# A change to a kernel

A Trainium2 kernel in Tile. Each change is traced through the code before it is run; then its result is given, and at the end why.

## The inputs

From the reference program:

~~~python
D_MODEL = 1024
BATCH = 1
SEQ = 512
DEPTH = 2
N_MIXERS = 4
RMS_EPS = 1e-6
LN_EPS = 1e-5
NEG_INF = -1e30
BIG = 1e9
D_FF = -(-8 * D_MODEL // (3 * 256)) * 256
CONV_WIDTH = 31
NSA_HEAD_DIM = 64
NSA_HEADS = D_MODEL // NSA_HEAD_DIM
NSA_KV_GROUPS = 4
NSA_CMP_BLOCK = 32
NSA_CMP_STRIDE = 16
NSA_SLC_BLOCK = 64
NSA_TOP_N = 16
NSA_LOCAL_BLOCKS = 2
NSA_WINDOW = 512
NSA_Q_CHUNK = 32
NSA_PROJ = NSA_HEADS * NSA_HEAD_DIM + 6 * NSA_KV_GROUPS * NSA_HEAD_DIM + 3 * NSA_HEADS
ROPE_THETA = 500000.0
ROPE_DIMS = NSA_HEAD_DIM // 4
S5_GROUP = 16
S5_STATE = 64
S5_N_GROUPS = D_MODEL // S5_GROUP
POOL_WINDOWS = (2, 4, 8, 16)
POOL_GROUP = D_MODEL // len(POOL_WINDOWS)
kernel_name = 'hybrid_conv_nsa_s5_pool_trunk'
~~~

The reference program's inputs, by name, type and shape:

~~~text
x: float32 [1, 512, 1024]
positions: int32 [512]
norm_mix: float32 [2, 1024]
norm_ffn: float32 [2, 1024]
ffn_w_in: float32 [2, 1024, 5632]
ffn_w_out: float32 [2, 2816, 1024]
conv_w_in: float32 [1, 1024, 2048]
conv_b_in: float32 [1, 2048]
conv_w_dw: float32 [1, 31, 1024]
conv_b_dw: float32 [1, 1024]
conv_ln_g: float32 [1, 1024]
conv_ln_b: float32 [1, 1024]
conv_w_out: float32 [1, 1024, 1024]
nsa_w_in: float32 [1, 1024, 2608]
nsa_q_gain: float32 [1, 64]
nsa_k_gain: float32 [1, 3, 64]
nsa_cmp_pos: float32 [1, 2, 32, 64]
nsa_cmp_w1: float32 [1, 2, 2048, 64]
nsa_cmp_b1: float32 [1, 2, 64]
nsa_cmp_w2: float32 [1, 2, 64, 64]
nsa_w_out: float32 [1, 1024, 1024]
s5_lam_re: float32 [0, 64, 64]
s5_lam_im: float32 [0, 64, 64]
s5_log_step: float32 [0, 64]
s5_b_re: float32 [0, 64, 64, 16]
s5_b_im: float32 [0, 64, 64, 16]
s5_c_re: float32 [0, 64, 16, 64]
s5_c_im: float32 [0, 64, 16, 64]
s5_d: float32 [0, 1024]
s5_w_glu: float32 [0, 1024, 2048]
s5_b_glu: float32 [0, 2048]
pool_w: float32 [0, 4, 256, 256]
pool_scale: float32 [0, 1024]
~~~

## The kernel

This version passes the check below. Parts that the changes do not touch are left out, as marked.

~~~python
import math
from contextlib import ExitStack
import numpy as np
import concourse.bass as bass
import concourse.tile as tile
from concourse import mybir
from concourse._compat import with_exitstack
F32 = mybir.dt.float32
F32R = mybir.dt.float32r
BF16 = mybir.dt.bfloat16
I32 = mybir.dt.int32
AF = mybir.ActivationFunctionType
ALU = mybir.AluOpType
AX = mybir.AxisListType
PSUM = bass.MemoryType.PSUM
P = 128
T = 512
D = 1024
NK = 8
# ... lines 20 to 30 left out
VW = 448
# ... lines 32 to 42 left out
N_MASK = 0
N_VM = 128
N_SEL = N_VM + 256
N_E = N_SEL + 72
NNSA = N_E + 768
DVE_CONV = (0, 1, 4)
POOL_CONV = (2, 3)
PE_CONV = (5, 6, 7)
BAND_BUFS = 3
ACT_BANDS = 3
def _two_pi_pieces():
    rest, out = 2.0 * math.pi, []
    for _ in range(4):
# ... lines 56 to 58 left out
        out.append(piece)
        rest -= piece
    out.append(float(np.float32(rest)))
    return out
@with_exitstack
def trunk(ctx: ExitStack, tc: tile.TileContext, A, out):
    nc = tc.nc
    ctx.enter_context(tc.manual_schedule())
    cst = ctx.enter_context(tc.tile_pool(name="cst", bufs=1))
    xp = ctx.enter_context(tc.tile_pool(name="xp", bufs=1))
    wp = ctx.enter_context(tc.tile_pool(name="wp", bufs=3))
    tp = ctx.enter_context(tc.tile_pool(name="tp", bufs=2))
    hx = [ExitStack()]
    hps = [hx[0].enter_context(tc.tile_pool(name="hp", bufs=1))]
    cnt = [0]
    def nm(s):
        cnt[0] += 1
        return f"{s}_{cnt[0]}"
    units = []
    def add(name, i, cols):
        units.append((A[name][i], cols))
# ... lines 80 to 104 left out
        add("nw_v3", i, 840)
        if i % 2:
            add("nw_v2", i // 2, 560)
# ... lines 108 to 114 stand in the diff
            return
        ap, cols = units[i]
# ... lines 117 to 139 stand in the diff
    nc.sync.dma_start(vec, A["vec"])
    x = [xp.tile([P, T], F32, tag=f"x{m}", name=f"x{m}") for m in range(NK)]
    for m in range(NK):
        nc.sync.dma_start(x[m], A["xT"][m])
        if m < 3:
            w_dma(m)
    wdw = cst.tile([P, NK * TAPS], F32, name="wdw")
    nc.gpsimd.dma_start(wdw, A["wdw"])
    cc = cst.tile([P, NCST], F32, name="cc")
    nc.gpsimd.dma_start(cc, A["cc"])
# ... lines 150 to 158 left out
    def mm3(ps, wh, wl, xh, xl, first, last):
        nc.tensor.matmul(ps, wh, xh, start=first, stop=False)
        nc.tensor.matmul(ps, wh, xl, start=False, stop=False)
        nc.tensor.matmul(ps, wl, xh, start=False, stop=last)
# ... lines 163 to 178 left out
    hh, hl = [None] * NK, [None] * NK
    def split_x(m, gcol):
        hh[m] = hps[0].tile([P, T], F32R, tag=f"hh{m}", name=nm(f"hh{m}"))
        hl[m] = hps[0].tile([P, T], F32R, tag=f"hl{m}", name=nm(f"hl{m}"))
        g = v(gcol + m)
        nc.scalar.activation(hh[m], x[m], AF.Copy, scale=g)
        nc.vector.scalar_tensor_tensor(hl[m], x[m], g, hh[m], ALU.mult, ALU.subtract)
    def sum_x(m, acc, eng=None):
        if m == 0:
            nc.scalar.activation(acc, x[m], AF.Square)
        else:
            sq = tp.tile([P, T], F32, tag="sq", name=nm("sq"))
            nc.scalar.activation(sq, x[m], AF.Square)
            (eng or nc.gpsimd).tensor_tensor(acc, acc, sq, ALU.add)
# ... lines 193 to 198 left out
        ps = pool.tile([P, T], F32, tag=tag, name=nm("ssq"))
# ... lines 200 to 204 left out
    def norm_b(r, pool, tag):
        ps2 = pool.tile([P, T], F32, tag=tag, name=nm("rbc"))
        for t in range(4):
            nc.tensor.matmul(ps2[:, t * P:(t + 1) * P], r[:, t:t + 1].to_broadcast([P, P]), ident,
                             start=True, stop=True)
# ... lines 210 to 234 stand in the diff
        with ExitStack() as cx:
            cp = cx.enter_context(tc.tile_pool(name="cp", bufs=1, side="right"))
            ct = cx.enter_context(tc.tile_pool(name="ct", bufs=2, side="right"))
            px = ExitStack()
            pm = px.enter_context(tc.tile_pool(name="pm", bufs=5, space=PSUM))
            pc = px.enter_context(tc.tile_pool(name="pc", bufs=2, space=PSUM))
            pa = px.enter_context(tc.tile_pool(name="pa", bufs=1, space=PSUM))
            u = [cp.tile([P, 32 + T], F32, tag=f"u{i}", name=f"u{i}") for i in range(NK)]
            for i in range(NK):
                nc.gpsimd.memset(u[i][:, :32], 0.0)
            vch = [t[:, 32:] for t in u]
            vt = [None] * NK
            npe = len(PE_CONV)
            wtab = cp.tile([P, npe, 2, 32], F32, name="wtab")
            nc.gpsimd.dma_start(wtab, A["wtab"])
            i64 = cp.tile([P, 64], F32, name="i64")
            nc.gpsimd.dma_start(i64, A["i64"])
            wth = cp.tile([P, npe, 2, 32], F32R, name="wth")
            wtl = cp.tile([P, npe, 2, 32], F32R, name="wtl")
            band = {}
            def make_band(n, eng):
                j, g = divmod(n, 2)
                b = []
                for s, w in ((0, wth), (1, wtl)):
                    t = cp.tile([P, 32, 64], F32R, tag=f"bd{s}", bufs=BAND_BUFS, name=f"bd{j}{g}{s}")
# ... lines 260 to 264 left out
            pss = [pm.tile([P, T], F32, tag="pm", name=nm("pp")) for _ in range(4)]
# ... lines 266 to 281 left out
                gr = ct.tile([P, T], F32, tag="A", bufs=3, name=f"gr{i}")
# ... lines 283 to 294 left out
            taps = []
            def conv_dve(chs, then):
                cs = {}
                def first(i):
                    def f():
                        cs[i] = pc.tile([P, T], F32, tag="pc", name=f"cv{i}")
                        nc.vector.tensor_scalar(cs[i], u[i][:, 2:2 + T], wtap(i, 0), v(V_BDW + i),
                                                ALU.mult, ALU.add)
                    return f
                def tap(i, j):
                    def f():
                        nc.vector.scalar_tensor_tensor(cs[i], u[i][:, 2 + j:2 + j + T], wtap(i, j), cs[i],
                                                       ALU.mult, ALU.add)
                        if j == TAPS - 1:
                            vt[i] = cs[i]
                            then(i)
                    return f
                taps.extend(first(i) for i in chs)
                taps.extend(tap(i, j) for j in range(1, TAPS) for i in chs)
            def fill(us):
                while us > 0.34 and taps:
                    taps.pop(0)()
                    us -= 0.68
            def conv_pool(i):
                c = cp.tile([P, T], F32, tag=f"cq{i}", name=f"cq{i}")
                nc.gpsimd.tensor_scalar(c, u[i][:, 2:2 + T], wtap(i, 0), v(V_BDW + i), ALU.mult, ALU.add)
                def part(j0, j1):
                    for j in range(j0, j1):
                        t = ct.tile([P, T], F32, tag="ptap", bufs=3, name=nm("ptap"))
                        nc.scalar.activation(t, u[i][:, 2 + j:2 + j + T], AF.Copy, scale=wtap(i, j))
# ... lines 325 to 328 left out
            def conv_pe_load(j, i):
                ups = []
                for g in range(2):
                    f = cp.tile([P, 272], F32, tag=f"uf{g}", bufs=2, name=f"uf{i}{g}")
                    nc.gpsimd.memset(f[:, :16], 0.0)
# ... lines 334 to 346 stand in the diff
                    uh, ul = ups[g]
                    for s in range(16):
                        a = slice(16 - s, 272 - s)
# ... lines 350 to 355 stand in the diff
                ce = ct.tile([P, 2, 256], F32, tag="B", bufs=3, name=f"ce{i}")
                for g in range(2):
                    nc.scalar.activation(ce[:, g, :], ps[:, g, :], AF.Identity, bias=v(V_BDW2 + 2 * i + g))
                c = cp.tile([P, 2, 256], F32, tag=f"c{j}", name=f"c{i}")
                for g in range(2):
                    for par in range(2):
                        nc.sync.dma_start(c[g * 64:g * 64 + 64, par, :], ce[par * 64:par * 64 + 64, g, :])
                vt[i] = c
            sh, st = {}, {}
            def ln_shift(chs):
                ps = pa.tile([P, T], F32, tag="pa", name="shift")
                for n, i in enumerate(chs):
                    nc.tensor.matmul(ps, onesb, vt[i], start=n == 0, stop=n == len(chs) - 1)
                s = ct.tile([P, T], F32, tag="s", name="s", bufs=1)
                nc.scalar.activation(s, ps, AF.Copy, scale=float(D / (128 * len(chs))))
                sh["s"] = s
            def ln_stat(i, first, last):
                if first:
                    st["m"] = pm.tile([P, T], F32, tag="pm", name="lnm")
                    st["q"] = pm.tile([P, T], F32, tag="pm", name="lnq")
                s = sh["s"]
                if i in PE_CONV:
                    nc.vector.tensor_tensor(vch[i].rearrange("p (t two) -> p two t", two=2), vt[i],
                                            s.rearrange("p (t two) -> p two t", two=2), ALU.subtract)
                else:
                    nc.vector.tensor_tensor(vch[i], vt[i], s, ALU.subtract)
                sq = ct.tile([P, T], F32, tag="A", bufs=3, name=f"lsq{i}")
                nc.scalar.activation(sq, vch[i], AF.Square)
                nc.tensor.matmul(st["m"], onesb, vch[i], start=first, stop=last)
                nc.tensor.matmul(st["q"], onesb, sq, start=first, stop=last)
            def keep(i):
                nc.scalar.activation(vch[i], vt[i], AF.Copy)
                vt[i] = vch[i]
            ups, pend = {}, None
            pool_parts = []
            def pool_run(n):
                while n and pool_parts:
                    part, j0 = pool_parts[0]
                    j1 = min(j0 + n, TAPS)
                    part(j0, j1)
                    n -= j1 - j0
                    if j1 == TAPS:
                        pool_parts.pop(0)
                    else:
                        pool_parts[0] = (part, j1)
            def after_glu(i):
                if i in POOL_CONV:
                    pool_parts.append((conv_pool(i), 1))
                if i in PE_CONV:
                    j = PE_CONV.index(i)
                    ups[j] = conv_pe_load(j, i)
                if i == DVE_CONV[1]:
# ... lines 408 to 454 stand in the diff
            mean = ct.tile([P, T], F32, tag="s", name="mean", bufs=1)
            nc.scalar.activation(mean, st["m"], AF.Copy)
# ... lines 457 to 459 left out
            nc.vector.tensor_tensor(var, st["q"], m2, ALU.subtract)
            nc.vector.tensor_scalar(var, var, 0.0, LN_EPS, ALU.max, ALU.add)
            for i in range(2):
                nc.vector.tensor_tensor(vch[i], vch[i], mean, ALU.subtract)
            rs = rsqrt(ct, var, P, T, "lnr")
# ... lines 465 to 485 stand in the diff
                nc.vector.tensor_tensor(x[m], x[m], ps, ALU.add)
                finish_x(m, V_NF0, acc)
# ... lines 488 to 497 stand in the diff
            def norm_2():
                box["R"] = norm_b(box["r"], pa, "pa")
            pss = proj_start(pm, "pm", hh, hl, {5: norm_1, 7: norm_2})
            R = box["R"]
            ah, al = [], []
            def act(f, pG, pU):
                g = ft.tile([P, T], F32, tag="g", name=nm("g"))
                nc.vector.tensor_tensor(g, pG, R, ALU.mult)
                nc.scalar.activation(g, g, AF.Silu)
                y = ft.tile([P, T], F32, tag="y", name=nm("y"))
                nc.vector.tensor_tensor(y, pU, R, ALU.mult)
                nc.vector.tensor_tensor(y, y, g, ALU.mult)
                h_ = fp.tile([P, T], F32R, tag=f"ah{f}", name=nm("ah"))
                l_ = fp.tile([P, T], F32R, tag=f"al{f}", name=nm("al"))
                nc.scalar.activation(h_, y, AF.Copy)
                nc.vector.tensor_tensor(l_, y, h_, ALU.subtract)
                ah.append(h_)
                al.append(l_)
            act(0, pss[0], pss[1])
            act(1, pss[2], pss[3])
            for f in range(2, NF):
                pG = proj_tile(pm, "pm")
                pU = proj_tile(pm, "pm")
                act(f, pG, pU)
            acc = new_acc() if gnext is not None else None
            for m in range(NK):
                ps = pm.tile([P, T], F32, tag="pm", name=nm("fo"))
# ... lines 525 to 536 left out
    def rope_tables():
        cosT = cst.tile([P, T], F32, name="cosT")
        sinT = cst.tile([P, T], F32, name="sinT")
        pos = tp.tile([P, T], I32, tag="sq", name="pos")
        nc.gpsimd.dma_start(pos, A["positions"].partition_broadcast(P))
        pf = tp.tile([P, T], F32, tag="sq", name="posf")
        n = tp.tile([P, T], F32, tag="sq", name="ropen")
# ... lines 544 to 558 left out
        return cosT, sinT
    def nsa(acc, cosT, sinT, gnext):
# ... lines 561 to 567 stand in the diff
        kst, klo, kcb, vcb = {}, {}, [], {}
# ... lines 569 to 585 stand in the diff
            y = rsqrt(C["p"], a, n, T, "qr", eng)
            yh = C["p"].tile([n, T], F32R, tag="qyh", name=nm("qyh"))
            yl = C["p"].tile([n, T], F32R, tag="qyl", name=nm("qyl"))
            nc.scalar.activation(yh, y, AF.Copy)
            nc.vector.tensor_tensor(yl, y, yh, ALU.subtract)
            return yh, yl
        def qk_norm(C, q, c, n, y, dst, pp, tag):
            bc = pp.tile([P, T], F32, tag=tag, name=nm("bc"))
            nc.tensor.matmul(bc, C["er"][:n, c, :], y[0], start=True, stop=False)
            nc.tensor.matmul(bc, C["er"][:n, c, :], y[1], start=False, stop=True)
            if dst is None:
                nc.vector.tensor_tensor(q, q, bc, ALU.mult)
            else:
# ... lines 599 to 609 stand in the diff
                t = kp.tile([P, 16, P], F32, tag="w1", name=f"w1_{c}{hf}", bufs=2)
                nc.gpsimd.memset(t, 0.0)
                for par in range(2):
# ... lines 613 to 640 stand in the diff
        def seq16(t):
            return t.rearrange("p (n q) -> p n q", q=16)
        def post_1(q, gc):
            sq = kp.tile([P, T], F32, tag="qsq", name=nm("qsq"))
            nc.scalar.activation(sq, q, AF.Square)
            sh_ = kp.tile([P, T], F32R, tag="qsh", name=nm("qsh"), bufs=2)
            sl_ = kp.tile([P, T], F32R, tag="qsl", name=nm("qsl"), bufs=2)
            nc.scalar.activation(sh_, sq, AF.Copy)
            nc.scalar.activation(q, q, AF.Copy, scale=v(gc))
            rot = C["rots"][rot_n[0] % 2]
            rot_n[0] += 1
# ... lines 652 to 661 stand in the diff
            nc.gpsimd.tensor_tensor(t1, rot, sinT, ALU.mult)
            nc.vector.tensor_tensor(q, q, cosT, ALU.mult)
            nc.vector.tensor_tensor(q, q, t1, ALU.add)
        def k_evac(c, ps):
            q = ap_.tile([P, T], F32, tag=f"kst{c}", name=nm("kraw"))
            nc.vector.tensor_tensor(q, ps, R, ALU.mult)
            ks.append(q)
            if c == 0:
                box["k"] = p2.tile([P, T], F32, tag="p2", name="ksq")
            box["kz", c] = post_1(q, V_KG + c // 2)
        def k_post(c):
            post_2(ks[c], box["kz", c], c, 12, box["k"], c == 0, c == 5)
        def q_evac(j, ps):
            q = op.tile([P, T], F32, tag=f"o{j}", name=nm("qraw"))
            nc.vector.tensor_tensor(q, ps, R, ALU.mult)
            oT.append(q)
            box["qz", j] = post_1(q, V_QG)
        def q_post(j):
            g, jj = divmod(j, 4)
            if jj == 0:
                box["q", g] = p2.tile([P, T], F32, tag="p2", name=nm("psq"))
# ... lines 683 to 706 stand in the diff
            pB = p2.tile([P, 2, 32], F32, tag="p2", name=nm("pB"))
            for q in range(16):
                nc.tensor.matmul(pA, w1[c, 0][:, q, :], kr[c][:, :, q, 0:32], start=q == 0, stop=q == 15)
            for q in range(16):
                nc.tensor.matmul(pB, w1[c, 1][:, q, :], kr[c][:, :, q, 2:34], start=q == 0, stop=q == 15)
            hb = kp.tile([P, 2, 32], F32, name=f"hb{c}")
            nc.vector.tensor_copy(hb, pB)
            hid = kp.tile([P, 2, 32], F32, name=f"hid{c}")
            nc.gpsimd.memset(hid, 0.0)
            cb = kp.tile([P, 1], F32, name=f"cb{c}")
            nc.vector.tensor_tensor(cb, pA[:, 0, 0:1], hb[:, 0, 31:32], ALU.add)
            nc.vector.tensor_tensor(cb, cb, v(V_CB + c), ALU.add)
            hv = hid[:, :, :31]
            nc.vector.scalar_tensor_tensor(hv, pA[:, :, 1:32], cb, hb[:, :, 0:31], ALU.add, ALU.add)
            t = kp.tile([P, 2, 31], F32, name=f"gt{c}")
# ... lines 722 to 727 left out
            box["hid", c] = hid
        def cmp_out(c):
            hid = box["hid", c]
            for a in range(2):
                pk = p2.tile([P, P], F32, tag="p2", name=nm("pk"))
# ... lines 733 to 740 left out
                else:
# ... lines 742 to 744 left out
                    for jj in range(2):
                        vm = kp.tile([P, P], F32, tag="vm", name=nm("vm"))
                        nc.vector.tensor_tensor(vm, pk, C["z"][:, N_VM + jj * 128:N_VM + jj * 128 + 128], ALU.mult)
                        vch_ = ap_.tile([P, P], F32R, name=f"vch{a}{jj}")
                        vcl_ = ap_.tile([P, P], F32R, name=f"vcl{a}{jj}")
                        nc.scalar.activation(vch_, vm, AF.Copy)
                        nc.vector.tensor_tensor(vcl_, vm, vch_, ALU.subtract)
                        vcb[a, jj] = (vch_, vcl_)
        k_evac(0, pss[0])
        k_evac(1, pss[1])
        for a in range(2):
            nc.vector.tensor_tensor(to_cmp(1, a), seq16(pss[2 + a]), seq16(R), ALU.mult)
        for c in range(2, 6):
            ps = proj_tile(px, "px")
# ... lines 759 to 764 left out
        ps = proj_tile(px, "px")
        k_post(5)
        box["ky"] = qk_rs(C, box["k"], 12, nc.vector)
        q_evac(0, ps)
        ps = proj_tile(px, "px")
        q_post(0)
# ... lines 771 to 778 stand in the diff
                    k_norm(c)
# ... lines 780 to 796 stand in the diff
                cmp_mlp(1)
            q_evac(j, ps)
        nrt = ap_.tile([P, 4], F32, name="nrt")
# ... lines 800 to 803 left out
        def v_mm(wn, pst, k0, n):
            wh, wl = wn
            for t in range(4):
                for k in range(k0, k0 + n):
                    c = slice((k - k0) * 280, (k - k0 + 1) * 280)
                    tk = slice(t * P, (t + 1) * P)
                    nc.tensor.matmul(pst[t], hh[k][:, tk], wh[:, c], start=k == 0, stop=False)
                    nc.tensor.matmul(pst[t], hh[k][:, tk], wl[:, c], start=False, stop=False)
                    nc.tensor.matmul(pst[t], hl[k][:, tk], wh[:, c], start=False, stop=k == NK - 1)
        def v_evac(hf, pst):
            br = 1 + hf
            for t in range(4):
# ... lines 816 to 818 left out
                nc.scalar.activation(vview(vh[br], t), src, AF.Copy, scale=r1)
                nc.vector.scalar_tensor_tensor(vview(vl[br], t), src, r1, vview(vh[br], t), ALU.mult, ALU.subtract)
# ... lines 821 to 825 left out
        for hf in range(2):
            psv[hf] = [px.tile([P, 280], F32, tag="px", name=nm("pv")) for _ in range(4)]
# ... lines 828 to 837 left out
            if hf == 0:
# ... lines 839 to 841 left out
                av = pool(cx, "av", 1, side="right", reuse_waits="tile")
                for br in (1, 2):
                    vh[br] = av.tile([P, 4 * VW + 64], F32R, name=f"vh{br}")
                    vl[br] = av.tile([P, 4 * VW + 64], F32R, name=f"vl{br}")
                    vf[br] = av.tile([P, VW + 64], F32, name=f"vf{br}")
                    nc.gpsimd.memset(vh[br].bitcast(F32), 0.0)
                    nc.gpsimd.memset(vl[br].bitcast(F32), 0.0)
                    nc.gpsimd.memset(vf[br], 0.0)
                gates = av.tile([P, 4, 48], F32, name="gates")
            wn = next_w()
# ... lines 852 to 859 left out
        ppx.close()
        sx = ExitStack()
        rw = dict(reuse_waits="tile")
        qp = pool(sx, "qp", 2, side="right", **rw)
        q3 = pool(sx, "q3", 2, **rw)
        pm = pool(sx, "apm", 1, space=PSUM, **rw)
        pS = pool(sx, "apS", 3, space=PSUM, **rw)
        pT = pool(sx, "apT", 3, space=PSUM, **rw)
        pO = pool(sx, "apO", 1, space=PSUM, **rw)
        qst, pcT = {}, {}
# ... lines 870 to 884 stand in the diff
                    qst[j, par] = S
            def scores(jj):
                q = oT[2 * p + jj]
                ps = pm.tile([P, 4, 64], F32, tag="pm", name=nm("psc"))
                for t in range(4):
                    nc.tensor.matmul(ps[:, t, :], q[:, t * P:(t + 1) * P], kcb[a], start=True, stop=True)
# ... lines 891 to 903 stand in the diff
                    .unsqueeze(2).to_broadcast([P, 4, 4, 32]), ALU.mult)
                l = qp.tile([P, 16], F32, tag="cl", name=nm("cl"))
                nc.vector.tensor_reduce(l, s3, AX.X, ALU.add)
                nc.vector.tensor_scalar(l, l, 0.5, None, ALU.max)
                nc.vector.reciprocal(l, l)
                r0 = 2 * (p % 2)
                gv = gates[:, :, 8 * a:8 * a + 8].rearrange("p t (h r) -> p t r h", h=2)[:, :, r0:r0 + 2, :]
                lv = l.rearrange("p (t j h) -> p t j h", t=4, j=2)
                nc.vector.tensor_tensor(lv, lv, gv, ALU.mult)
                nc.vector.tensor_tensor(s3, s3, l.unsqueeze(2).to_broadcast([P, 16, 32]), ALU.mult)
            def trans():
                pt = pm.tile([P, T], F32, tag="pm", name=nm("pct"))
                for t in range(4):
                    nc.tensor.transpose(pt[:, t * P:(t + 1) * P], sc[:, t].rearrange("p j n -> p (j n)"), ident)
                ph = q3.tile([P, T], F32R, tag="pch", name=nm("pch"))
                pl = q3.tile([P, T], F32R, tag="pcl", name=nm("pcl"))
# ... lines 920 to 926 stand in the diff
            U = dict(j=j, par=par, br=br)
            U["P"] = q3.tile([P, 1280], F32, tag="Pm", name=nm("Pm"))
# ... lines 929 to 931 left out
        def scores(U, t):
            j, par, br = U["j"], U["par"], U["br"]
            a, r = divmod(j, 4)
            g = 2 * a + par
            h = 4 * g + r
            stk, ks_, kl = qst[j, par], kst[br, g], klo[br, a]
            lo = slice(par * 64, par * 64 + 64)
            w = P * (t + 1)
            n = max(w, 256)
            tq = slice(t * P, (t + 1) * P)
            mx, sm = U["mx"][:, t:t + 1], U["sm"][:, t:t + 1]
            ps = pS.tile([P, T], F32, tag="S", name=nm("S"))
            nc.tensor.matmul(ps[:, :n], stk[:, tq], ks_[:, :n], start=True, stop=False)
            nc.tensor.matmul(ps[:, :n], stk[lo, tq], kl[lo, :n], start=False, stop=False)
            nc.tensor.matmul(ps[:, t * P:w], idb, mskb, start=False, stop=True)
            nc.vector.tensor_reduce(mx, ps[:, :w], AX.X, ALU.max)
            nc.vector.tensor_scalar(mx, mx, -SCALE, None, ALU.mult)
            Pt = U["P"][:, offs(t):offs(t) + w]
            nc.scalar.activation(Pt, ps[:, :w], AF.Exp, bias=mx, scale=SCALE, accum_out=sm)
            def weigh():
                nc.vector.reciprocal(sm, sm)
                nc.gpsimd.tensor_scalar(Pt, Pt, sm, gates[:, t, br * 16 + h:br * 16 + h + 1], ALU.mult, ALU.mult)
            return weigh
# ... lines 955 to 961 left out
            pt = pT.tile([P, T], F32, tag="T", name=nm("T"))
            for t in range(kc, 4):
                o = offs(t) + P * kc
                nc.tensor.transpose(pt[:, (t - kc) * P:(t - kc + 1) * P], U["P"][:, o:o + P], ident)
# ... lines 966 to 972 left out
        def values(U, kc):
            j, par, br = U["j"], U["par"], U["br"]
            a, r = divmod(j, 4)
            first = par == 0 and br == 1
            last = par == 1 and br == 2
# ... lines 978 to 998 left out
        us = [(j, par, br) for j in range(8) for par in range(2) for br in (1, 2)]
        N = len(us)
        fill_ = []
        U = {}
        for n in range(N + 2):
# ... lines 1004 to 1008 left out
            if S:
                w3 = scores(U[n], 3)
                w2 = scores(U[n], 2)
# ... lines 1012 to 1039 left out
        with ExitStack() as sx:
            po = pool(sx, "apo", 8, space=PSUM, **rw)
# ... lines 1042 to 1044 left out
            for j in range(NK):
                h_ = ohp.tile([P, T], F32R, name=nm("oh"))
                l_ = ohp.tile([P, T], F32R, name=nm("ol"))
# ... lines 1048 to 1052 left out
                ps = proj_tile(po, "po", oh, ol)
# ... lines 1054 to 1079 left out
    for jj in range(2):
        for par in range(2):
# ... lines 1082 to 1084 left out
def _layout(a):
# ... lines 1086 to 1089 left out
    def cols(v):
# ... lines 1091 to 1112 left out
    bd = f["conv_b_dw"][0].reshape(NK, 2, 64)
# ... lines 1114 to 1144 left out
    fs, fi, o8, o6 = [], [], [], []
# ... lines 1146 to 1160 left out
    for hf in range(2):
        z = np.concatenate([kv[1 + hf][1], gt[:, hf * 24:hf * 24 + 24]], 1).reshape(NK, P, 280).transpose(1, 0, 2)
        v3 += [z[:, 0:3].reshape(P, 840), z[:, 3:6].reshape(P, 840)]
        v2.append(z[:, 6:].reshape(P, 560))
# ... lines 1165 to 1171 left out
    o["cw2"] = f["nsa_cmp_w2"][0]
    ps = f["nsa_cmp_pos"][0].transpose(2, 0, 1)
    o["cpos"] = np.concatenate([ps, ps], 0)
    return {k: np.ascontiguousarray(x) for k, x in o.items()}
def kernel(**inputs):
    import concourse.bacc as bacc
    from concourse.bass_utils import run_bass_kernel_spmd
    nc = bacc.Bacc("TRN2", target_bir_lowering=False, num_devices=1)
    arrays = _layout(inputs)
    aps = {k: nc.dram_tensor(k, a.shape, mybir.dt.from_np(a.dtype), kind="ExternalInput").ap()
           for k, a in arrays.items()}
    out = nc.dram_tensor("outT", (NK, P, T), F32, kind="ExternalOutput").ap()
    with tile.TileContext(nc) as tc:
        trunk(tc, aps, out)
    r = run_bass_kernel_spmd(nc, [arrays], core_ids=[0])
    got = np.asarray(r.results[0]["outT"])
    return np.ascontiguousarray(got.reshape(D, T).T).reshape(1, T, D)
~~~

## The check

Each version is built for the chip and then run in the instruction-level simulator with its race detector on. The run must end, and the outputs must be finite and agree with the reference within bounds. A version can fail by a data race, a semaphore race, a deadlock, NaN or inf, wrong values, a read of memory that it has not written, or a refusal by the build. The simulator fills memory that was never written with NaN and refuses most reads of bytes that still belong to an earlier tile. Tile gives a tile its slot at its first write; tiles of one tag take their slots in the order in which the code first writes them, while other ready work may be reordered; a deadlock over slots is found when the kernel is built. The race detector takes semaphore waits and drains, with what follows from them, as order. Queue order serves between TensorE's matmuls and transposes, except in the row-tile case below; on another engine it does not order a compute instruction's write after an earlier compute instruction's read, whatever the distance. It also counts as data races, when nothing orders them, two engines on one PSUM bank and 32-partition quadrant, reads included; two matmuls from different row tiles of one tiling mode into one bank and quadrant; and two Pool instructions in which different Q7 cores both read or both write the same 16 partitions, the cores being counted from each operand's start partition. A wait on an engine's compute instruction covers its earlier compute instructions. Most reads of SBUF or PSUM bytes last written under another tensor's name are refused, padding included.

## Change 1, to the kernel above

~~~diff
--- before.py
+++ after.py
@@ -108,7 +108,7 @@
     for i in range(8):
         add("nw_o", i, 1024)
     add_ffn(1)
-    raws, split = {}, {}
+    raws, split, los = {}, {}, set()
     state = {"next": 0}
     def w_dma(i):
         if i in raws or i >= len(units):
@@ -117,23 +117,30 @@
         t = wp.tile([P, 1024], F32, tag="wr", name=f"wr{i}")
         nc.sync.dma_start(t[:, :cols], ap)
         raws[i] = t
-    def w_split(i):
+    def w_hi(i):
         if i in split or i >= len(units):
             return
         w_dma(i)
         cols = units[i][1]
-        r = raws[i]
         hi = wp.tile([P, 1024], F32R, tag="wh", name=f"wh{i}", bufs=2)
         lo = wp.tile([P, 1024], F32R, tag="wl", name=f"wl{i}", bufs=2)
-        nc.scalar.activation(hi[:, :cols], r[:, :cols], AF.Copy)
-        nc.vector.tensor_tensor(lo[:, :cols], r[:, :cols], hi[:, :cols], ALU.subtract)
+        nc.scalar.activation(hi[:, :cols], raws[i][:, :cols], AF.Copy)
         split[i] = (hi, lo)
-    def next_w(look=1):
+    def w_lo(i=None):
+        i = state["next"] if i is None else i
+        if i in los or i >= len(units):
+            return
+        cols = units[i][1]
+        hi, lo = split[i]
+        nc.vector.tensor_tensor(lo[:, :cols], raws[i][:, :cols], hi[:, :cols], ALU.subtract)
+        los.add(i)
+    def next_w():
         i = state["next"]
+        w_hi(i)
+        w_lo(i)
         state["next"] += 1
-        for k in range(i, i + look + 1):
-            w_split(k)
-        for k in range(i, i + look + 3):
+        w_hi(i + 1)
+        for k in range(i, i + 4):
             w_dma(k)
         return split[i]
     vec = cst.tile([P, NVEC], F32, name="vec")
@@ -210,25 +217,36 @@
         R = tp.tile([P, T], F32, tag="Rb", name=nm("Rb"), bufs=1)
         nc.scalar.activation(R, ps2, AF.Copy)
         return R
-    def proj_start(pool, tag, xh, xl, hooks):
+    def proj_start(pool, tag, xh, xl, hooks=None, pre=None):
+        hooks = hooks or {}
         pss = [pool.tile([P, T], F32, tag=tag, name=nm("pp")) for _ in range(4)]
+        if pre:
+            pre(0)
         for i in range(4):
             wh, wl = next_w()
             for k2 in range(2):
                 k = 2 * i + k2
+                if pre and k + 1 < NK:
+                    pre(k + 1)
                 for m in range(4):
                     c = slice(k2 * T + m * P, k2 * T + (m + 1) * P)
                     mm3(pss[m], wh[:, c], wl[:, c], xh[k], xl[k], k == 0, k == NK - 1)
+                if k2 == 0:
+                    w_lo()
                 if k in hooks:
                     hooks[k]()
         return pss
-    def proj_tile(pool, tag, xh=None, xl=None):
+    def proj_tile(pool, tag, xh=None, xl=None, mid=None):
         xh, xl = xh or hh, xl or hl
         ps = pool.tile([P, T], F32, tag=tag, name=nm("pp"))
         wh, wl = next_w()
         for k in range(NK):
             c = slice(k * P, (k + 1) * P)
             mm3(ps, wh[:, c], wl[:, c], xh[k], xl[k], k == 0, k == NK - 1)
+            if k == 3:
+                w_lo()
+                if mid:
+                    mid()
         return ps
     def conv_module():
         acc = new_acc()
@@ -334,13 +352,18 @@
                     for par in range(2):
                         nc.sync.dma_start(f[par * 64:par * 64 + 64, 16:],
                                           u[i][g * 64:g * 64 + 64, 32 + 256 * par:288 + 256 * par])
+                    ups.append(f)
+                return ups
+            def conv_pe_split(i, fs):
+                ups = []
+                for g, f in enumerate(fs):
                     h_ = cp.tile([P, 272], F32R, tag=f"uh{g}", bufs=2, name=f"uh{i}{g}")
                     l_ = cp.tile([P, 272], F32R, tag=f"ul{g}", bufs=2, name=f"ul{i}{g}")
                     nc.scalar.activation(h_, f, AF.Copy)
                     nc.vector.tensor_tensor(l_, f, h_, ALU.subtract)
                     ups.append((h_, l_))
                 return ups
-            def conv_pe(j, i, ups):
+            def conv_pe(j, i, ups, mid):
                 ps = pa.tile([P, 2, 256], F32, tag="pa", name=f"cpe{i}")
                 for g in range(2):
                     bh, bl = band[j, g]
@@ -350,6 +373,8 @@
                         m = slice(2 * s, 2 * s + 2)
                         mm3(ps[:, g, :], bh[:, m, :].rearrange("p a b -> p (a b)"),
                             bl[:, m, :].rearrange("p a b -> p (a b)"), uh[:, a], ul[:, a], s == 0, s == 15)
+                        if s % 8 == 7:
+                            mid()
                     n = 2 * j + g + BAND_BUFS
                     if n < 2 * npe:
                         make_band(n, nc.vector)
@@ -408,47 +433,47 @@
                     conv_dve(DVE_CONV[:2], keep)
                 if i in DVE_CONV[2:]:
                     conv_dve((i,), lambda i: None)
+            def bg(us):
+                def f():
+                    fill(us)
+                    pool_run(2)
+                return f
             for i in range(2, NK):
-                pA = proj_tile(pm, "pm")
+                bg(0.5)()
+                pA = proj_tile(pm, "pm", mid=bg(1.0))
                 if i == 2:
                     R = norm_b(r, pa, "pa")
                     glu(0, pss[0], pss[1])
                     glu(1, pss[2], pss[3])
                     after_glu(0)
                     after_glu(1)
-                    fill(1.5)
                 else:
                     glu(i - 1, *pend)
                     after_glu(i - 1)
-                    fill(2.0)
-                pool_run(4)
-                pG = proj_tile(pm, "pm")
-                fill(4.0)
-                pool_run(4)
+                    bg(1.3)()
+                pG = proj_tile(pm, "pm", mid=bg(2.0))
+                if i - 1 in PE_CONV:
+                    j = PE_CONV.index(i - 1)
+                    ups[j] = conv_pe_split(i - 1, ups[j])
                 pend = (pA, pG)
                 if i - 2 in PE_CONV:
                     j = PE_CONV.index(i - 2)
-                    conv_pe(j, i - 2, ups[j])
-                    fill(6.0)
-                    pool_run(8)
+                    fill(4.0)
+                    conv_pe(j, i - 2, ups[j], bg(2.0))
             glu(NK - 1, *pend)
             after_glu(NK - 1)
-            fill(2.0)
-            first = True
-            for j in range(npe - 2, npe):
-                if j == npe - 2:
-                    ln_shift(DVE_CONV[:2])
-                    ln_stat(DVE_CONV[0], True, False)
-                    ln_stat(DVE_CONV[1], False, False)
-                    ln_stat(PE_CONV[0], False, False)
-                conv_pe(j, PE_CONV[j], ups[j])
-                fill(8.0)
-                pool_run(8)
-            for i in POOL_CONV:
-                pool_run(100)
+            bg(3.0)()
+            conv_pe(npe - 2, PE_CONV[-2], ups[npe - 2], bg(3.0))
+            ups[npe - 1] = conv_pe_split(PE_CONV[-1], ups[npe - 1])
+            conv_pe(npe - 1, PE_CONV[-1], ups[npe - 1], bg(3.0))
+            while len(taps) > 8 or pool_parts:
+                bg(4.0)()
+            ln_shift(DVE_CONV[:2])
+            ln_stat(DVE_CONV[0], True, False)
+            ln_stat(DVE_CONV[1], False, False)
+            for i in PE_CONV + POOL_CONV:
+                fill(1.0)
                 ln_stat(i, False, False)
-            for j in range(npe - 2, npe):
-                ln_stat(PE_CONV[j], False, False)
             fill(1000)
             for n, i in enumerate(DVE_CONV[2:]):
                 ln_stat(i, False, n == len(DVE_CONV) - 3)
@@ -465,21 +490,22 @@
             px.close()
             po = cx.enter_context(tc.tile_pool(name="po", bufs=6, space=PSUM, reuse_waits="tile"))
             ah, al = [], []
-            for i in range(NK):
+            def ln_out(i):
                 if i > 1:
                     nc.vector.tensor_tensor(vch[i], vch[i], mean, ALU.subtract)
                 nc.vector.tensor_tensor(vch[i], vch[i], rs, ALU.mult)
                 y = ct.tile([P, T], F32, tag="A", bufs=3, name=f"lny{i}")
                 nc.scalar.activation(y, vch[i], AF.Silu, scale=v(V_LNG + i), bias=v(V_LNB + i))
                 if i % 4 == 0:
-                    ah4, al4 = (cp.tile([P, 4, T], F32R, tag=f"bd{s}", bufs=BAND_BUFS, name=f"a{s}{i}")
-                                for s in range(2))
-                h_, l_ = ah4[:, i % 4, :], al4[:, i % 4, :]
+                    box["a4"] = [cp.tile([P, 4, T], F32R, tag=f"bd{s}", bufs=BAND_BUFS, name=f"a{s}{i}")
+                                 for s in range(2)]
+                h_, l_ = (z[:, i % 4, :] for z in box["a4"])
                 nc.scalar.activation(h_, y, AF.Copy)
                 nc.vector.tensor_tensor(l_, y, h_, ALU.subtract)
                 ah.append(h_)
                 al.append(l_)
-            pss = proj_start(po, "po", ah, al, {})
+            box = {}
+            pss = proj_start(po, "po", ah, al, pre=ln_out)
             acc = new_acc()
             for m in range(NK):
                 ps = pss[m] if m < 4 else proj_tile(po, "po", ah, al)
@@ -488,10 +514,10 @@
         return acc
     def ffn(acc, gnext):
         with ExitStack() as cx:
-            fp = cx.enter_context(tc.tile_pool(name="fp", bufs=1, side="right"))
-            ft = cx.enter_context(tc.tile_pool(name="ft", bufs=2, side="right"))
-            pm = cx.enter_context(tc.tile_pool(name="fpm", bufs=6, space=PSUM))
-            pa = cx.enter_context(tc.tile_pool(name="fpa", bufs=2, space=PSUM))
+            fp = cx.enter_context(tc.tile_pool(name="fp", bufs=1, side="right", reuse_waits="tile"))
+            ft = cx.enter_context(tc.tile_pool(name="ft", bufs=2, side="right", reuse_waits="tile"))
+            pm = cx.enter_context(tc.tile_pool(name="fpm", bufs=6, space=PSUM, reuse_waits="tile"))
+            pa = cx.enter_context(tc.tile_pool(name="fpa", bufs=2, space=PSUM, reuse_waits="tile"))
             box = {}
             def norm_1():
                 box["r"] = norm_a(acc, pa, "pa")
@@ -561,7 +587,7 @@
         cx = ExitStack()
         def pool(cxx, name, bufs, **kw):
             return cxx.enter_context(tc.tile_pool(name=name, bufs=bufs, **kw))
-        ap_ = pool(cx, "ap", 1, side="right")
+        ap_ = pool(cx, "ap", 1, side="right", reuse_waits="tile")
         idb = ap_.tile([P, P], BF16, name="idb")
         nc.scalar.activation(idb, ident, AF.Copy)
         mskb = ap_.tile([P, P], BF16, name="mskb")
@@ -569,17 +595,18 @@
         rot_n = [0]
         def consts(p, n, nc_):
             z = p.tile([P, NNSA], F32, name=nm("cn"))
-            nc.gpsimd.dma_start(z, A["cn"])
+            nc.sync.dma_start(z, A["cn"])
             selr = p.tile([P, 6, 12], F32R, name=nm("selr"))
-            nc.scalar.activation(selr, z[:, N_SEL:N_SEL + 72].rearrange("p (a b) -> p a b", a=6), AF.Copy)
             er = p.tile([n, nc_, P], F32R, name=nm("er"))
-            nc.scalar.activation(er, z[:n, N_E:N_E + nc_ * P].rearrange("p (a b) -> p a b", a=nc_), AF.Copy)
+            def split_c():
+                nc.scalar.activation(selr, z[:, N_SEL:N_SEL + 72].rearrange("p (a b) -> p a b", a=6), AF.Copy)
+                nc.scalar.activation(er, z[:n, N_E:N_E + nc_ * P].rearrange("p (a b) -> p a b", a=nc_), AF.Copy)
             rots = []
             for i in range(2):
                 r_ = p.tile([P, T], F32, name=nm("rot"))
                 nc.gpsimd.memset(r_, 0.0)
                 rots.append(r_)
-            return dict(z=z, selr=selr, er=er, rots=rots, p=p)
+            return dict(z=z, selr=selr, er=er, rots=rots, p=p, split=split_c)
         def qk_rs(C, ps, n, eng):
             a = C["p"].tile([n, T], F32, tag="qa", name=nm("qa"))
             nc.vector.tensor_scalar(a, ps[:n], RMS_EPS, None, ALU.add)
@@ -599,11 +626,11 @@
                 d, s = dst
                 nc.vector.tensor_tensor(d, s(q), s(bc), ALU.mult)
         ppx = ExitStack()
-        px = pool(ppx, "apx", 4, space=PSUM)
-        p2 = pool(ppx, "ap2", 4, space=PSUM)
-        op = pool(cx, "op", 1, side="right")
+        px = pool(ppx, "apx", 4, space=PSUM, reuse_waits="tile")
+        p2 = pool(ppx, "ap2", 4, space=PSUM, reuse_waits="tile")
+        op = pool(cx, "op", 1, side="right", reuse_waits="tile")
         sx = ExitStack()
-        kp = pool(sx, "kp", 1, side="right")
+        kp = pool(sx, "kp", 1, side="right", reuse_waits="tile")
         w1 = {}
         def load_w1(c):
             for hf in range(2):
@@ -613,28 +640,27 @@
                     nc.gpsimd.dma_start(t[par * 64:par * 64 + 64, :, par * 64:par * 64 + 64],
                                         A["cw1"][c][:, 16 * hf:16 * hf + 16])
                 w1[c, hf] = t
-        load_w1(0)
-        kr = []
-        for c in range(2):
-            t = kp.tile([P, 2, 16, 34], F32, name=f"kr{c}")
-            for a in range(2):
-                nc.gpsimd.dma_start(t[:, a, :, 0], A["cpos"][:, c, :16])
-                nc.gpsimd.dma_start(t[:, a, :, 33], A["cpos"][:, c, 16:])
-            kr.append(t)
+        kr = [kp.tile([P, 2, 16, 34], F32, name=f"kr{c}") for c in range(2)]
         C = consts(kp, 12, 6)
-        nc.scalar.activation(mskb, C["z"][:, N_MASK:N_MASK + 128], AF.Copy)
         w2 = kp.tile([P, 2, P], F32, name="w2")
-        nc.gpsimd.memset(w2, 0.0)
-        for c in range(2):
-            for par in range(2):
-                nc.gpsimd.dma_start(w2[par * 64:par * 64 + 64, c, par * 64:par * 64 + 64], A["cw2"][c])
+        def loads():
+            nc.scalar.activation(mskb, C["z"][:, N_MASK:N_MASK + 128], AF.Copy)
+            for c in range(2):
+                for a in range(2):
+                    nc.gpsimd.dma_start(kr[c][:, a, :, 0], A["cpos"][:, c, :16])
+                    nc.gpsimd.dma_start(kr[c][:, a, :, 33], A["cpos"][:, c, 16:])
+            load_w1(0)
+            nc.gpsimd.memset(w2, 0.0)
+            for c in range(2):
+                for par in range(2):
+                    nc.gpsimd.dma_start(w2[par * 64:par * 64 + 64, c, par * 64:par * 64 + 64], A["cw2"][c])
         ks, oT = [], []
         box = {}
         def norm_1():
             box["r"] = norm_a(acc, p2, "p2")
         def norm_2():
             box["R"] = norm_b(box["r"], p2, "p2")
-        pss = proj_start(px, "px", hh, hl, {5: norm_1, 7: norm_2})
+        pss = proj_start(px, "px", hh, hl, {2: loads, 3: C["split"], 5: norm_1, 7: norm_2})
         rt, R = box["r"], box["R"]
         def to_cmp(c, a):
             return kr[c][:, a, :, 1:33].rearrange("p q n -> p n q")
@@ -652,10 +678,10 @@
             for b in (0, 64):
                 nc.sync.dma_start(rot[b:b + 8], q[b + 8:b + 16])
                 nc.sync.dma_start(rot[b + 8:b + 16], q[b:b + 8])
+            return sq, sh_, sl_, rot
+        def post_2(q, z, c, n, ps, first, last):
+            sq, sh_, sl_, rot = z
             nc.vector.tensor_tensor(sl_, sq, sh_, ALU.subtract)
-            return sh_, sl_, rot
-        def post_2(q, z, c, n, ps, first, last):
-            sh_, sl_, rot = z
             nc.tensor.matmul(ps[:n], C["selr"][:, c, :n], sh_, start=first, stop=False)
             nc.tensor.matmul(ps[:n], C["selr"][:, c, :n], sl_, start=False, stop=last)
             t1 = kp.tile([P, T], F32, tag="t1", name=nm("t1"))
@@ -683,24 +709,26 @@
             post_2(oT[j], box["qz", j], jj, 8, box["q", g], jj == 0, jj == 3)
         def q_norm(j):
             qk_norm(C, oT[j], j % 4, 8, box["qy", j // 4], None, p2, "p2")
-        def k_stack(c):
-            br, a = divmod(c, 2)
-            k = ks[c]
-            kl = ap_.tile([P, T], F32R, name=f"kl{br}{a}")
-            klo[br, a] = kl
+        def k_move(c):
             k2s = []
             for par in range(2):
                 hs = slice(par * 64, par * 64 + 64)
                 k2 = kp.tile([P, T], F32, tag="k2", name=nm("k2"), bufs=2)
                 for half in range(2):
-                    nc.sync.dma_start(k2[half * 64:half * 64 + 64], k[hs])
+                    nc.sync.dma_start(k2[half * 64:half * 64 + 64], ks[c][hs])
                 k2s.append(k2)
+            box["k2", c] = k2s
+        def k_stack(c):
+            br, a = divmod(c, 2)
+            kl = ap_.tile([P, T], F32R, name=f"kl{br}{a}")
+            klo[br, a] = kl
             for par in range(2):
+                k2 = box["k2", c][par]
                 hs = slice(par * 64, par * 64 + 64)
                 tag = f"kst{c}" if par else f"ks{br}{a}"
                 t = ap_.tile([P, T], F32R, tag=tag, name=nm("kst"))
-                nc.scalar.activation(t, k2s[par], AF.Copy)
-                nc.vector.tensor_tensor(kl[hs], k2s[par][hs], t[hs], ALU.subtract)
+                nc.scalar.activation(t, k2, AF.Copy)
+                nc.vector.tensor_tensor(kl[hs], k2[hs], t[hs], ALU.subtract)
                 kst[br, 2 * a + par] = t
         def cmp_mlp(c):
             pA = p2.tile([P, 2, 32], F32, tag="p2", name=nm("pA"))
@@ -771,8 +799,24 @@
         q_evac(1, ps)
         def k_norm(c):
             qk_norm(C, ks[c], c, 12, box["ky"], None if c > 1 else (to_cmp(0, c), seq16), p2, "p2")
+        def mids(j):
+            def f():
+                if j == 3:
+                    k_move(2)
+                elif j == 4:
+                    k_stack(2)
+                    k_move(3)
+                elif j == 5:
+                    k_stack(3)
+                    k_move(4)
+                elif j == 6:
+                    k_stack(4)
+                    k_move(5)
+                elif j == 7:
+                    k_stack(5)
+            return f
         for j in range(2, NK):
-            ps = proj_tile(px, "px")
+            ps = proj_tile(px, "px", mid=mids(j))
             q_post(j - 1)
             if j == 2:
                 for c in range(3):
@@ -780,17 +824,12 @@
             elif j == 3:
                 for c in range(3, 6):
                     k_norm(c)
-                k_stack(2)
             elif j == 4:
                 box["qy", 0] = qk_rs(C, box["q", 0], 8, nc.gpsimd)
                 cmp_mlp(0)
-                k_stack(3)
             elif j == 5:
                 load_w1(1)
                 cmp_out(0)
-                k_stack(4)
-            elif j == 6:
-                k_stack(5)
             elif j == 7:
                 q_norm(0)
                 q_norm(1)
@@ -870,15 +909,20 @@
         def q_pair(p):
             a = p // 2
             sc = qp.tile([P, 4, 2, 64], F32, tag="sc", name=nm("sc"), bufs=1)
-            def stacks(jj):
-                j = 2 * p + jj
-                q = oT[j]
+            def move(jj):
+                q = oT[2 * p + jj]
+                box["q2", jj] = []
                 for par in range(2):
                     hs = slice(par * 64, par * 64 + 64)
-                    ls = slice(64 - par * 64, 128 - par * 64)
                     q2 = qp.tile([P, T], F32, tag="q2", name=nm("q2"))
                     for half in range(2):
                         nc.sync.dma_start(q2[half * 64:half * 64 + 64], q[hs])
+                    box["q2", jj].append(q2)
+            def stacks(jj):
+                j = 2 * p + jj
+                for par in range(2):
+                    ls = slice(64 - par * 64, 128 - par * 64)
+                    q2 = box["q2", jj][par]
                     S = qp.tile([P, T], F32R, tag=f"S{par}", name=nm("St"), bufs=3)
                     nc.scalar.activation(S, q2, AF.Copy)
                     nc.vector.tensor_tensor(S[ls], q2[ls], S[ls], ALU.subtract)
@@ -891,13 +935,15 @@
                 nc.vector.scalar_tensor_tensor(
                     sc[:, :, jj, :], ps, SCALE,
                     cc[:, C_CADD:C_CADD + 256].rearrange("p (t n) -> p t n", t=4), ALU.mult, ALU.add)
-            def soft():
+            def soft_a():
                 s3 = sc.rearrange("p t j (h n) -> p (t j h) n", h=2)
                 m = qp.tile([P, 16], F32, tag="cm", name=nm("cm"))
                 nc.vector.tensor_reduce(m, s3, AX.X, ALU.max)
                 nc.vector.tensor_tensor(s3, s3, m.unsqueeze(2).to_broadcast([P, 16, 32]), ALU.subtract)
                 sf = sc.rearrange("p t j n -> p (t j n)")
                 nc.scalar.activation(sf, sf, AF.Exp)
+            def soft_b():
+                s3 = sc.rearrange("p t j (h n) -> p (t j h) n", h=2)
                 s5 = sc.rearrange("p t j (h n) -> p t (j h) n", h=2)
                 nc.vector.tensor_tensor(
                     s5, s5, cc[:, C_CMUL:C_CMUL + 128].rearrange("p (t n) -> p t n", t=4)
@@ -920,7 +966,8 @@
                 nc.scalar.activation(ph, pt, AF.Copy)
                 nc.vector.tensor_tensor(pl, pt, ph, ALU.subtract)
                 pcT[p] = (ph, pl)
-            return [lambda: stacks(0), lambda: scores(0), lambda: scores(1), soft, trans, lambda: stacks(1)]
+            return [lambda: (move(0), scores(0)), lambda: (stacks(0), scores(1)), lambda: (move(1), soft_a()),
+                    lambda: (stacks(1), soft_b()), trans]
         def offs(t):
             return P * t * (t + 1) // 2
         def begin(j, par, br):
~~~

### Trace

1. The diff, hunk by hunk.
 - `w_split` becomes `w_hi` (scalar) and `w_lo` (vector, set `los`); tags `wr` (3), `wh` (2), `wl` (2).
 - `proj_start` gains `pre` and a `w_lo()` at each even k; `proj_tile` gains `w_lo()` and `mid` at k == 3.
 - `conv_pe_load` returns the `uf` tiles, `conv_pe_split` writes `uh`/`ul`, and `conv_pe` calls `mid` after s = 7 and s = 15.
 - The conv loop is paced by `bg`; `ln_shift`/`ln_stat` move behind all PE convolutions.
 - `ln_out` replaces the loop that wrote `ah`/`al`; it is called as `pre`. Tags `bd0`, `bd1`, `A`.
 - The ffn pools, and the `ap`, `apx`, `ap2`, `op` and `kp` pools, take `reuse_waits="tile"`.
 - `consts` loads `z` on sync and defers `selr`/`er` to `split`; `loads` defers `mskb`, `kr` columns, `w1`, `w2`.
 - `post_1` drops the subtract into `sl_`; `post_2` takes it, with `sq` carried along.
 - `k_stack` splits into `k_move` (DMAs into `k2`) and `k_stack`, called from `mids(j)`.
 - `stacks` in `q_pair` splits into `move` and `stacks`; `soft` into `soft_a` and `soft_b`; the list goes from six items to five.

2. Weights. First trip i = 0: `w_hi(0)`, `w_lo(0)`, `w_hi(1)`, then DMAs 0 to 3. With `wr` at 3 slots, wr3 takes wr0's slot. Are wr0's readers already issued? Both `w_hi(0)` and `w_lo(0)` precede it. Middle trip i = 10: wh11 takes wh9's slot, and unit 9's matmuls are issued; wl11 follows at the next `w_lo()`. Last trip: `w_hi(i + 1)` returns through `i >= len(units)`. `split[i]` exists whenever `w_lo()` runs, because `next_w` called `w_hi(i + 1)`. Closed.

3. Convolution split. Channel 5 is loaded at loop trip 6 (`after_glu(5)`), split in the same trip after `pG`, and convolved at trip 7. Channel 6 is loaded and split at trip 7. Channel 7 is loaded after the loop: its `uf` tiles take channel 5's slots, whose readers in `conv_pe_split(5)` are issued. `uh` for channel 7 takes channel 5's slot after `conv_pe(0)`. The callback touches `pc`, `ptap` and Pool tiles, never `pa`, so the open accumulation in `pa` stays alone. Closed.

4. Statistics order. Does `ln_shift` meet finished vt[0] and vt[1]? `while len(taps) > 8 or pool_parts` leaves at most 8 taps. The queue holds the taps of channels 0 and 1 first and then channel 4's 31, so the remaining 8 belong to channel 4. Both `keep` calls have run. `pool_parts` is empty, so Pool channels are finished as well. `fill(1000)` precedes `ln_stat(4, False, True)`: n = 0 equals 3 - 3, the last flag is right. Tag `s` (1 buffer): `mean` is written after all `ln_stat` calls. Closed.

5. `ln_out`. `pre(0)` runs first, and `pre(k + 1)` before the matmuls of k, so `xh[k]` always exists. The allocations a0 and a4 of `bd` are the seventh and eighth, in slots of bands 3 and 4, whose matmuls are issued. Closed.

6. `loads` at k = 2 and `split` at k = 3 of the projection run before `to_cmp`, `post_2` and `k_norm`, which read `kr`, `selr` and `er`. `C["z"]` is written by the sync DMA before `loads` reads the mask. Whether left-out lines call `consts` again cannot be seen. The visible uses close.

7. `post_1`/`post_2`. The allocation, unchanged, is `sq = kp.tile([P, T], F32, tag="qsq", name=nm("qsq"))`. No `bufs` is given, and `kp = pool(sx, "kp", 1, ...)`, so `qsq` has one slot. `qsh` and `qsl` say `bufs=2`. Formerly `nc.vector.tensor_tensor(sl_, sq, sh_, ALU.subtract)` was in `post_1`, so each `sq` had its last reader before the next `post_1`. Now the reader is in `post_2`. Can two `post_1` calls run with no `post_2` between?

8. The call lines are contiguous:
 `k_evac(0, pss[0])`
 `k_evac(1, pss[1])`
 `k_evac` calls `post_1`; `k_post` calls `post_2`. So sq(0) takes the only slot, then sq(1) is first written by `nc.scalar.activation(sq, q, AF.Square)` while sq(0)'s reader, sl_(0) in `k_post(0)`, is still to come. Between them stand the `to_cmp` products and at least `ps = proj_tile(px, "px")` of c = 2 or left-out lines after it; no `post_2` precedes sq(1).

9. Does anything let sq(1) proceed? Its slot is freed only after sl_(0), on the vector engine. The kernel runs under `tc.manual_schedule()`, so code order stands on each engine. Scalar: Square for sq(1), then sh_(1), the scaling of q(1), then `w_hi` in the next `next_w`. Vector: q(1), `to_cmp`, then `w_lo(i)` and, in `proj_tile`, `w_lo()` for unit i + 1, which reads the `hi` that scalar writes behind sq(1). sl_(0) stands behind that `w_lo()`. So sq(1) waits for sl_(0), sl_(0) stands behind `w_lo()`, and `w_lo()` waits for `w_hi`, which stands behind sq(1). The cycle is closed, and slot allocation alone already has sq(1) with no free slot while a later-coded reader holds it.

10. Could free reordering escape it? sl_(0) needs only sq(0), sh_(0) and a `qsl` slot, so a scheduler at liberty to move it early would break the cycle. The kernel asks for manual order, which leaves little room for that.

11. The later q calls alternate: `q_post(0)` precedes the printed `q_evac(1, ps)`, and in the loop `q_post(j - 1)` precedes `q_evac(j, ps)`. Those close on one slot; the fault sits at the first k pair.

12. `k_move`: two k2 tiles per c, 2 slots. At j = 4 `k_stack(2)` reads before `k_move(3)` writes; j = 5, 6, 7 repeat it. `k_norm(2)` is coded in trip 2, before `k_move(2)` in trip 3. The `kst{c}` tag is reused after ks[c]'s DMAs. Closed.

13. `q_pair`: `q2` has 2 slots; move(0), stacks(0), move(1), stacks(1) alternate. `S0`/`S1` keep 3 slots. `soft_b` follows `soft_a`, and `trans` comes last. The pacing of the five items is left out.

14. Weighing: the only fault found is the single `qsq` slot held across two `post_1` calls. It does not depend on timing and is met when the schedule is built, before any value is computed. The forecast is a deadlock over the slot.

Verdict before the run: it deadlocks (chance of passing: 5 in 100).

### Result

The version deadlocked.

~~~text
DeadlockException: Deadlock detected!
Tile qsq_331_4517 (needed by I-4518, InstActivation from kernel.py::671) is waiting for a slot of tag 'qsq' of pool 'kp' (bufs=1); all of that tag's slots are held by qsq_327_4505.
If the tiles on a line above must be live at the same time, raise bufs= for their tag or give some of them another tag.
  line 1231, in kernel: with tile.TileContext(nc) as tc:
~~~

## Trying a fix

Steps 7 to 9 found it: `qsq_327_4505` is sq(0), holding the one slot of tag `qsq` in `kp`, and `qsq_331_4517` is sq(1), which the Square I-4518 writes first. The repair chosen is to keep two squares until `post_2` without a fresh 2 KiB; the two-slot `qsl` tiles, idle until then, offer that.

~~~diff
--- before.py
+++ after.py
@@ -668,8 +668,8 @@
             return t.rearrange("p (n q) -> p n q", q=16)
         def post_1(q, gc):
-            sq = kp.tile([P, T], F32, tag="qsq", name=nm("qsq"))
-            nc.scalar.activation(sq, q, AF.Square)
             sh_ = kp.tile([P, T], F32R, tag="qsh", name=nm("qsh"), bufs=2)
             sl_ = kp.tile([P, T], F32R, tag="qsl", name=nm("qsl"), bufs=2)
+            sq = sl_.bitcast(F32)
+            nc.scalar.activation(sq, q, AF.Square)
             nc.scalar.activation(sh_, sq, AF.Copy)
             nc.scalar.activation(q, q, AF.Copy, scale=v(gc))
~~~

The square now lies in the `qsl` tile, and the subtract in `post_2` overwrites it in place after `sh_` was copied from it. `qsl` then lives from `post_1` to the matmuls of `post_2`, as `qsh` does, and both have two slots. The pool loses a tag, so space is no risk. Risks are the float32 view as a compute operand and a later fault, chiefly the unseen pacing of the five `q_pair` items against three `S0`/`S1` slots. Chance of passing: 68 in 100.

The patched version was refused by the build.

~~~text
DOES NOT COMPILE: [INTERNAL_ERROR] [NCC_INLA001] Unhandled exception with message: === BIR verification failed ===
Reason: Instruction output is consumed by FP32r matmult I-4560 but is not rounded to FP32r
Instruction: I-4507
Opcode: Activation
Instruction Source: (Activation: I-4507)Source Kernel "kernel:"File "kernel.py",line 673
Output index: 0
Argument AP:
Access Pattern: [[512,128],[1,512]]
Offset: 0
Memory Location: {qsl_328_4506}@SB<0,156032>(128x2048)#Internal DebugInfo: <qsl_328_4506||[128, 512]>
[cut]
~~~

### A second try, on top of the first

The slot deadlock of `qsq` is gone, but the first patch fell short. The message names I-4507, an Activation on `qsl_328_4506` that the FP32r matmul I-4560 consumes: the Square through `sl_.bitcast(F32)`. It leaves unrounded values in a matmul operand, and the later rounded subtract does not satisfy the verifier. The square is therefore given a float32 tile of its own until `post_2`. Counted with `qsh`, two squares are live at most in the k pair. From q on one is live across a `mid`, where `k_move` holds two `k2` tiles. Three slots of `k2`, of the same shape and dtype, serve both, and total 6 KiB per partition, as one `qsq` and two `k2` did. Plain `bufs=2` on `qsq` would add 2 KiB to a layout whose free space is not printed.

~~~diff
--- before.py
+++ after.py
@@ -670,5 +670,5 @@
             sh_ = kp.tile([P, T], F32R, tag="qsh", name=nm("qsh"), bufs=2)
             sl_ = kp.tile([P, T], F32R, tag="qsl", name=nm("qsl"), bufs=2)
-            sq = sl_.bitcast(F32)
+            sq = kp.tile([P, T], F32, tag="k2", name=nm("qsq"), bufs=3)
             nc.scalar.activation(sq, q, AF.Square)
             nc.scalar.activation(sh_, sq, AF.Copy)
@@ -714,5 +714,5 @@
             for par in range(2):
                 hs = slice(par * 64, par * 64 + 64)
-                k2 = kp.tile([P, T], F32, tag="k2", name=nm("k2"), bufs=2)
+                k2 = kp.tile([P, T], F32, tag="k2", name=nm("k2"), bufs=3)
                 for half in range(2):
                     nc.sync.dma_start(k2[half * 64:half * 64 + 64], ks[c][hs])
~~~

The float32 square and the rounded `sl_` are separate again, so the matmul sees rounded writers only. In trip 4, `k_stack(2)` frees two slots before `k_move(3)` takes them, while the square of q 3 keeps the third; trips 5 and 6 repeat this. The first patched build went past slot scheduling, which makes a later slot deadlock unlikely. The new risk is a miscount in the shared tag through left-out calls; races and values remain untested. Chance of passing: 85 in 100.

The patched version passed the check.

The patched version passed, and the patch cures the fault: the square has a float32 tile until `post_2`, and no printed order or deferral is given up. The runs show that three `k2` slots suffice; "two squares are live at most in the k pair" rests partly on left-out calls, though the two `qsh` slots fit it. Neither hunk was tested alone, nor was plain `bufs=2`, and the patched version was not run on a chip.

## Why change 1 failed

The message shows the first half of the rule that decides the case: a tile waits when every slot of its tag is held. The other half is Tile's: a slot is held until the last use of its tile. Before the change the subtract into `sl_` stood in `post_1`, so each `sq` was finished before the next was written, and one slot was enough. After the change it stands in `post_2`, on the vector engine behind a `w_lo()` that needs scalar work queued behind the Square that waits for the slot. The first patch met a second rule, from the build: an Activation whose output tile an FP32r matmul consumes must round that output to FP32r, and here a rounded overwrite before the matmul did not lift the refusal. The message does not show that every kind of write is held to this: the kernel that passes clears the F32R tiles `vh` and `vl` with `memset` through `bitcast(F32)`.

On a chip. The build stops while the instructions are being ordered, so no program exists and nothing reaches a chip.

The trace in hindsight. Steps 7 and 8 decided it: one `qsq` slot, and two `post_1` calls before any `post_2`. Step 11's "the fault sits at the first k pair" is borne out by the message.

Step 12 is false in "j = 5, 6, 7 repeat it": at j = 7 `mids` runs only `k_stack(5)`, with no `k_move`; the repeat covers 5 and 6. Its closure still stands. Step 6 is inexact on `kr`: the `to_cmp` products and `k_norm` write it, and its printed reader is `cmp_mlp`.

Step 9 lists a `w_lo(i)` that issues nothing there, since the `w_lo()` in the last trip of `proj_start` already did that unit; the cycle runs through unit i + 1 and is untouched. Its position for `k_post(0)` rests partly on left-out lines, but no printed line puts it before the c = 2 `proj_tile`.

Step 10's doubt about freer ordering is not settled, since the patched version keeps `tc.manual_schedule()`.

To carry over. When a change moves a tile's last reader into a later function, list the calls of both functions in code order and compare how many such tiles are live at once with the tag's `bufs`, above all under a manual schedule. If another tile is to lend its space, check that each of its writers may write it in that dtype.
